# A change to a kernel

A Trainium2 kernel in Tile. Each change is traced through the code before it is run; then its result is given, and at the end why.

## The inputs

From the reference program:

~~~python
D_MODEL = 1024
BATCH = 1
SEQ = 512
DEPTH = 1
DEC_BATCH = 1
DEC_SEQ = 2048
PAST_LEN = 128
POOL_WINDOWS = (2, 4, 8, 16)
POOL_GROUPS = len(POOL_WINDOWS)
POOL_WIDTH = D_MODEL // 2
POOL_GROUP_DIM = POOL_WIDTH // POOL_GROUPS
N_HEADS = 8
QK_NOPE_DIM = 64
QK_ROPE_DIM = 32
QK_HEAD_DIM = QK_NOPE_DIM + QK_ROPE_DIM
V_HEAD_DIM = 64
Q_LORA_RANK = 256
KV_LORA_RANK = 128
ATTN_WIDTH = N_HEADS * V_HEAD_DIM
MIX_WIDTH = POOL_WIDTH + ATTN_WIDTH
IN_PROJ_WIDTH = POOL_WIDTH + Q_LORA_RANK + KV_LORA_RANK + QK_ROPE_DIM
Q_BLOCK = 128
ROPE_THETA = 10000.0
D_FF = 2816
CONV_WIDTH = 3
EPS = 1e-6
kernel_name = 'hymba_pool_mla_convffn_encoder'
_drawn_inputs = setup_inputs
def setup_inputs(seed: int = 0) -> dict:
    key = jax.random.key(seed)
    ks = jax.random.split(key, 20)
    f32 = jnp.float32
    def normal(k, shape, scale):
        return jax.random.normal(k, shape, f32) * scale
    def gain(k, shape):
        return 1.0 + 0.02 * jax.random.normal(k, shape, f32)
    return {
        'x_prompt': normal(ks[0], (BATCH, SEQ, D_MODEL), 1.0),
        'x_sample': normal(ks[1], (DEC_BATCH, DEC_SEQ, D_MODEL), 1.0),
        'norm_mix_g': gain(ks[2], (DEPTH, D_MODEL)),
        'w_in': normal(ks[3], (DEPTH, D_MODEL, IN_PROJ_WIDTH), D_MODEL ** -0.5),
        'q_norm_g': gain(ks[4], (DEPTH, Q_LORA_RANK)),
        'w_uq': normal(ks[5], (DEPTH, Q_LORA_RANK, N_HEADS * QK_HEAD_DIM), Q_LORA_RANK ** -0.5),
        'kv_norm_g': gain(ks[6], (DEPTH, KV_LORA_RANK)),
        'w_ukv': normal(ks[7], (DEPTH, KV_LORA_RANK, N_HEADS * (QK_NOPE_DIM + V_HEAD_DIM)), KV_LORA_RANK ** -0.5),
        'w_pool': normal(ks[8], (DEPTH, POOL_GROUPS, POOL_GROUP_DIM, POOL_GROUP_DIM), POOL_GROUP_DIM ** -0.5),
        'pool_scale': gain(ks[9], (DEPTH, POOL_WIDTH)),
        'w_out': normal(ks[10], (DEPTH, MIX_WIDTH, D_MODEL), MIX_WIDTH ** -0.5),
        'norm_ffn_g': gain(ks[11], (DEPTH, D_MODEL)),
        'w_up': normal(ks[12], (DEPTH, D_MODEL, 2 * D_FF), D_MODEL ** -0.5),
        'conv_w': normal(ks[13], (DEPTH, CONV_WIDTH, 2 * D_FF), CONV_WIDTH ** -0.5),
        'conv_b': normal(ks[14], (DEPTH, 2 * D_FF), 0.02),
        'w_down': normal(ks[15], (DEPTH, D_FF, D_MODEL), D_FF ** -0.5),
        'final_norm_g': gain(ks[16], (D_MODEL,)),
    }
def setup_inputs(seed=0):
    import zlib
    import numpy as np
    out = dict(_drawn_inputs(seed))
    spreads = {}
    factors = {'norm_mix_g': 4.712,
     'q_norm_g': 8.0,
     'kv_norm_g': 8.0,
     'pool_scale': 4.962,
     'norm_ffn_g': 13.149,
     'conv_b': 13.503,
     'final_norm_g': 8.164}
    for name, (base, spread) in spreads.items():
        noise = np.random.default_rng([zlib.crc32(name.encode()), seed]).standard_normal(out[name].shape)
        drawn = base * np.exp(spread * noise) if base else spread * noise
        out[name] = jnp.asarray(drawn.astype(out[name].dtype))
    for name, factor in factors.items():
        out[name] = (out[name] * factor).astype(out[name].dtype)
    return out
~~~

## The kernel

This version passes the check below. Parts that the changes do not touch are left out, as marked.

~~~python
import math
from contextlib import ExitStack
import numpy as np
import concourse.bass as bass
import concourse.tile as tile
from concourse import bass_isa, mybir
from concourse.masks import make_identity
from concourse._compat import with_exitstack
F16 = mybir.dt.float16
F32 = mybir.dt.float32
F32R = mybir.dt.float32r
I32 = mybir.dt.int32
AF = mybir.ActivationFunctionType
ALU = mybir.AluOpType
AX = mybir.AxisListType
PSUM = bass.MemoryType.PSUM
DRAM = bass.MemoryType.DRAM
P = 128
D = 1024
KT = D // P
POOL_W = 512
# ... lines 22 to 35 left out
LN_SHIFT = math.log(2.0 ** 14)
SCORE_SCALE = 1.0 / math.sqrt(QKD)
VW = 130
# ... lines 39 to 41 left out
def encoder(ctx, tc, ins, outs, seq_names=("x_prompt", "x_sample")):
# ... lines 43 to 46 left out
    for name, out in zip(seq_names, outs):
        s = ins[name].shape[1]
        seqs.append(dict(x=ins[name][0], y=out[0], S=s, base=base, name=name))
        base += s
    NTOK = base
    DFF = ins["w_down"].shape[1]
    NF = DFF // P
    cpool = ctx.enter_context(tc.tile_pool(name="const", bufs=1))
    dram = ctx.enter_context(tc.tile_pool(name="dram", bufs=1, space=DRAM))
    def tp(name, bufs, side="left", **kw):
        return tc.tile_pool(name=name, bufs=bufs, side=side, reuse_waits="tile", **kw)
    def small(shape, name, dt=F32, p=cpool, **kw):
        return p.tile(shape, dt, name=name, **kw)
    ident = small([P, P], "ident")
# ... lines 61 to 69 stand in the diff
        n_scale[0] += 1
        i = n_scale[0]
        if p is cpool:
            tags = [f"p2c{i}", f"p2s{i}", f"p2i{i}"]
        else:
            tags = ["p2c", f"p2s{n}", f"p2i{n}"]
        c = p.tile([P, n], F32, name=f"p2c{i}", tag=tags[0], bufs=bufs)
        s = p.tile([P, n], F32, name=f"p2s{i}", tag=tags[1], bufs=bufs)
        inv = p.tile([P, n], F32, name=f"p2i{i}", tag=tags[2], bufs=bufs)
        dve.tensor_scalar(out=c, in0=m, scalar1=1e-30, scalar2=1e30, op0=ALU.max, op1=ALU.min)
        dve.tensor_scalar(out=c.bitcast(I32), in0=c.bitcast(I32), scalar1=0x7F800000, scalar2=None,
                          op0=ALU.bitwise_and)
        dve.tensor_scalar(out=inv, in0=c, scalar1=pow2(1 - k), scalar2=None, op0=ALU.mult)
        dve.reciprocal(s, inv)
# ... lines 84 to 91 left out
    def recip(name, a, k=1.0, p=cpool):
        o = p.tile(list(a.shape), F32, name=name)
        if k != 1.0:
            dve.tensor_scalar(out=o, in0=a, scalar1=1.0 / k, scalar2=None, op0=ALU.mult)
            dve.reciprocal(o, o)
        else:
            dve.reciprocal(o, a)
        return o
    def split(hi, lo, src, scale=1.0):
        splits((hi, lo, src, scale))
    def splits(*parts):
        for hi, _, src, scale in parts:
            if isinstance(scale, float):
                act.activation(hi, src, AF.Copy, scale=scale)
            else:
                act.activation(hi, src, AF.Identity, scale=scale)
        for hi, lo, src, scale in parts:
            if isinstance(scale, float) and scale == 1.0:
                dve.tensor_tensor(out=lo, in0=src, in1=hi, op=ALU.subtract)
            else:
                dve.scalar_tensor_tensor(out=lo, in0=src, scalar=scale, in1=hi, op0=ALU.mult, op1=ALU.subtract)
    def scale_in_place(src, scale):
        dve.tensor_scalar(out=src, in0=src, scalar1=scale, scalar2=None, op0=ALU.mult)
    def split_by_pool(hi, lo, src, scale):
        if scale is not None:
            scale_in_place(src, scale)
        act.activation(hi, src, AF.Copy)
        pool.tensor_tensor(out=lo, in0=src, in1=hi, op=ALU.subtract)
    def rsqrt_steps(p, t, name):
        n = t.shape[-1]
        r = p.tile([P, n], F32, name=f"r_{name}", tag=f"rs_r{n}")
        pool.tensor_tensor(out=r, in0=t, in1=neg_half[:, :n], op=ALU.pow)
        yield r
# ... lines 125 to 128 left out
        yield r
# ... lines 130 to 154 left out
    def load_head(s, h):
        S = s["S"]
        i = 0 if s is seqs[0] else 1
# ... lines 158 to 167 left out
    gT = small([P, 23], "gT")
    ctab = small([P, 4, 2 * NF], "ctab")
    chunks = []
    for s in seqs:
        n = s["S"] // CT
        for c in range(n):
            chunks.append(dict(s=s, c=c, a0=c * CT, last=c == n - 1, id=f"{s['name'][2]}{c}"))
    NC = len(chunks)
    with tp("wA", 1) as wA, tp("pA", 2) as pA, tc.manual_schedule():
# ... lines 177 to 182 left out
        gs = small([P, 19], "gs")
        edge = wA.tile([P, 4, 2 * HALO], F32, name="edge")
        def load_x(k):
# ... lines 186 to 189 left out
            ch["xt"] = pA.tile([P, NT, D], F32, name=f"x_{ch['id']}", tag="xt")
# ... lines 191 to 198 left out
        def norm_sq(p, src, name, xn, steps=None):
            ssq = p.tile([P, NT], F32, name=f"ssq_{name}", tag="ssq")
            for t in range(NT):
                if steps:
                    next(steps)
                if xn is src:
# ... lines 205 to 207 left out
                act.activation(junk, src[:, t, :], AF.Square, accum_out=ssq[:, t:t + 1])
# ... lines 209 to 212 left out
        def norm_steps(p, src, name, xn, ssq, by_act=False):
            dve.tensor_scalar(out=ssq, in0=ssq, scalar1=1.0 / D, scalar2=EPS, op0=ALU.mult, op1=ALU.add)
            steps = rsqrt_steps(p, ssq, name)
            yield next(steps)
            r = next(steps)
            if by_act:
                dve.tensor_scalar(out=r, in0=r, scalar1=1024.0, scalar2=None, op0=ALU.mult)
                for t in range(NT):
                    act.activation(xn[:, t, :], src[:, t, :], AF.Identity, scale=r[:, t:t + 1])
# ... lines 222 to 227 left out
        def norm_T(ps, xn, hT, name, kp, g0):
            tpt = ps.tile([P, 2, CT], F32, name=f"tp_{name}{kp}", tag="mm" if ps is psM else "tp")
            for j in range(2):
                k = 2 * kp + j
                for t in range(NT):
                    pe.transpose(tpt[:, j, t * P:(t + 1) * P], xn[:, t, k * P:(k + 1) * P], ident)
# ... lines 234 to 240 left out
        raw = rawS_cm.enter_context(tp("rawS", 1, "right"))
# ... lines 242 to 245 left out
        w_uq_r = raw.tile([P, 2, H * QKD], F32, name="w_uq_r")
        w_ukv_r = raw.tile([P, H, 2, 64], F32, name="w_ukv_r")
        w_pl_r = raw.tile([P, 4, P], F32, name="w_pl_r")
        grow = raw.tile([23, P], F32, name="grow")
        crow = raw.tile([2 * NF, 4, P], F32, name="crow")
        am = raw.tile([P, 16], F32, name="am")
        amp = raw.tile([P, 8], F32, name="amp")
        amr = small([P, 16], "amr")
# ... lines 254 to 275 left out
        def amax(col, src, axis=AX.X, dst=None):
            d = am if dst is None else dst
            dve.tensor_reduce(d[:, col:col + 1], src, axis=axis, op=ALU.max, apply_absolute_value=True)
        def all_max(a, b):
            pool.partition_all_reduce(amr[:, a:b], am[:, a:b], channels=P, reduce_op=bass_isa.ReduceOp.max)
        gps = psL.tile([P, LATW], F32, name="gps", tag="lat")
        pe.transpose(gps[:, :23], grow, ident[:23, :23])
# ... lines 283 to 289 left out
        def w_lat_max(k):
            amax(k, w_lat_r[:, 2 * k:2 * k + 2, :], AX.XY, dst=amp)
# ... lines 292 to 316 left out
        def splits_lat():
            for kp in range(4):
# ... lines 319 to 321 left out
                if kp in (2, 3):
                    yield
# ... lines 324 to 329 left out
        amax(4, w_up_r[:, 0:2, :], AX.XY, dst=amp)
        for _ in rows:
            pass
        amax(5, w_up_r[:, 2:4, :], AX.XY, dst=amp)
        rawL_cm.close()
        def lat(k, ts, hook=None):
# ... lines 336 to 341 left out
            for t in ts:
# ... lines 343 to 346 left out
                ch["lps"].append(lp)
# ... lines 348 to 354 left out
            for t in ts:
                lp = ch["lps"][t]
                for j, (c0, c1) in enumerate(((0, QL), (QL, QL + KVL))):
                    junk = pA.tile([P, D], F32, name=f"junkl_{ch['id']}{t}{j}", tag="junk", bufs=1)
                    act.activation(junk[:, c0:c1], lp[:, c0:c1], AF.Square,
# ... lines 360 to 362 left out
        def lat_norm(k):
# ... lines 364 to 370 left out
            for t in range(NT):
                lp = ch["lps"][t]
                act.activation(latn[:, t, 0:QL], lp[:, 0:QL], AF.Identity, scale=r2[:, 2 * t:2 * t + 1])
                act.activation(latn[:, t, QL:QL + KVL], lp[:, QL:QL + KVL], AF.Identity,
                               scale=r2[:, 2 * t + 1:2 * t + 2])
# ... lines 376 to 384 left out
            pool.tensor_tensor(out=krr[:, :, 0:16], in0=krr[:, :, 0:16], in1=kt_[:, :, 0:16], op=ALU.subtract)
            pool.tensor_tensor(out=krr[:, :, 16:32], in0=krr[:, :, 16:32], in1=kt_[:, :, 16:32], op=ALU.add)
            ch["krr"] = krr
        def split_up(a, b):
            for k in range(a, b):
                hi, lo = (w_in_s[:, k, i, 0:POOL_W] for i in range(2))
                if k % 2:
                    split_by_pool(hi, lo, w_up_r[:, k, :], None)
                else:
                    split(hi, lo, w_up_r[:, k, :], swu[:, 0:1])
# ... lines 395 to 398 left out
        for k in range(2, 4):
            amax(4 + k, w_up_r[:, 2 * k:2 * k + 2, :], AX.XY, dst=amp)
# ... lines 401 to 408 left out
        for k in range(4):
            pe.transpose(cps[:, k, :], crow[:, k, :], ident[:2 * NF, :2 * NF])
# ... lines 411 to 415 left out
        uzc = small([P, NT, 2], "uzc")
        uzo = small([P, NT, 2], "uzo")
# ... lines 418 to 427 left out
        def upool(k, m):
# ... lines 429 to 442 left out
            if j == 1:
                act.activation(u[:, 2 * mp:2 * mp + 2, HALO:HALO + CT], ups, AF.Copy, scale=pow2(-21))
        def lat_T(k, part):
            ch = chunks[k]
            id_, latn, s, a0 = ch["id"], ch["latn"], ch["s"], ch["a0"]
            if part == 0:
                ch["lT"] = pA2.tile([P, 3, 2, CT], F16, name=f"lT_{id_}", tag="lT", bufs=2)
            lT = ch["lT"]
            t_ = psA.tile([P, 2, CT], F32, name=f"tl_{id_}{part}", tag="tp")
            if part == 0:
                for j in range(2):
                    for t in range(NT):
                        pe.transpose(t_[:, j, t * P:(t + 1) * P], latn[:, t, j * P:(j + 1) * P], ident)
# ... lines 456 to 458 left out
            for t in range(NT):
                pe.transpose(t_[:, 0, t * P:(t + 1) * P], latn[:, t, QL:QL + KVL], ident)
                pe.transpose(t_[:RD, 1, t * P:(t + 1) * P], ch["krr"][:, t, :], ident)
# ... lines 462 to 464 left out
        def keys_values(k, part):
            ch = chunks[k]
            id_, lT, s, a0 = ch["id"], ch["lT"], ch["s"], ch["a0"]
            if part == 0:
# ... lines 469 to 485 left out
        def queries(k):
# ... lines 487 to 503 left out
            dve.tensor_tensor(out=qa, in0=qps, in1=ch["rc"][:, 0:1, :].to_broadcast([P, 2, CT]), op=ALU.mult)
# ... lines 505 to 514 left out
        def pool_sums(k, u, eng):
            ch = chunks[k]
            c, last, id_ = ch["c"], ch["last"], ch["id"]
            W = CT + 2 * HALO
            bufs_ = [pA2.tile([P, 4, W], F32, name=f"s{id_}_{j}", tag=f"s{j}", bufs=1) for j in range(2)]
            cur, lo, hi = u, 0, W
            for lev in range(4):
                nxt = bufs_[lev % 2]
                if lev == 0:
                    lo += 1
                    x, y = cur[:, lev:, lo - 1:hi - 1], cur[:, lev:, lo:hi]
                else:
                    d = 2 ** (lev - 1)
                    lo, hi = lo + d, hi - d
                    x, y = cur[:, lev:, lo - d:hi - d], cur[:, lev:, lo + d:hi + d]
                eng.tensor_tensor(out=nxt[:, lev:, lo:hi], in0=x, in1=y, op=ALU.add)
                cur = nxt
                yield
            mid = slice(HALO, HALO + CT)
            es = []
            for cond, a, e in ((c == 0, 0, 0), (last, CT - HALO, HALO)):
                if cond:
                    for j in range(2):
# ... lines 538 to 540 left out
                        es.append((j, a, tmp))
            for g, w in enumerate(WINDOWS):
                sm = bufs_[g % 2][:, g, mid]
                dve.scalar_tensor_tensor(out=sm, in0=sm, scalar=1.0 / w, in1=u[:, g, mid],
                                         op0=ALU.mult, op1=ALU.subtract)
                yield
            for j, a, tmp in es:
                dve.tensor_tensor(out=bufs_[j][:, j::2, HALO + a:2 * HALO + a], in0=tmp,
                                  in1=u[:, j::2, HALO + a:2 * HALO + a], op=ALU.subtract)
            pls = pA2.tile([P, 2, 4, CT], F16, name=f"pls_{id_}", tag="pls", bufs=1)
            ch["pls"] = pls
            for j in range(2):
                split(pls[:, 0, j::2, :], pls[:, 1, j::2, :], bufs_[j][:, j::2, mid])
                yield
# ... lines 555 to 566 left out
        def halo(k):
# ... lines 568 to 571 left out
            else:
# ... lines 573 to 575 left out
                to_sum.append(k - 1)
            if ch["last"]:
                dve.memset(u[:, :, CT + HALO:CT + 2 * HALO], 0.0)
                to_sum.append(k)
        to_sum, to_mix = [], []
        cur_sum = [None]
        def sums(n=99):
            for _ in range(n):
                if cur_sum[0] is None:
# ... lines 585 to 589 left out
                if next(g, 1) == 1:
                    cur_sum[0] = None
                    to_mix.append(x)
# ... lines 593 to 599 left out
        amax(6, w_ukv_r[:, :, 0, :], AX.XY)
        amax(7, w_ukv_r[:, :, 1, :], AX.XY)
        amax(8, uq_v[:, :, :, 0:ND], AX.XYZ)
        amax(9, uq_v[:, :, :, ND:QKD], AX.XYZ)
        amax(10, w_pl_r, AX.XY)
# ... lines 605 to 611 left out
        qm = small([P, 1], "qm")
# ... lines 613 to 623 left out
        def split_uq(k):
            src = uq_v[:, k]
            hi, lo = (w_uq_s[:, k, i, :] for i in range(2))
            split(v(hi, 0, 512, ND), v(lo, 0, 512, ND), src[:, :, 0:ND], swq[:, 0:1])
            splits(*((v(hi, c, c + P, HR), v(lo, c, c + P, HR), src[:, :, r:r + HR], swqb[:, 0:1])
# ... lines 629 to 665 left out
        cs = recip("cs", qk_f, SCORE_SCALE)
        iswp = recip("iswp", swp)
        rho = small([P, 4], "rho")
# ... lines 669 to 717 left out
        lat_T(k, 1)
        keys_values(k - 1, 1)
        sums(4)
        sums()
        keys_values(k, 0)
        keys_values(k, 1)
        queries(k)
        mix()
        psA_cm.close()
    wC = out_ctx.enter_context(tp("wC", 1))
    w_o = wC.tile([P, 9, D], F32, name="w_o")
    iswo = wC.tile([P, 1], F32, name="iswo")
# ... lines 730 to 736 stand in the diff
            nc.sync.dma_start(w_o[:, m + 1, :], wo[:, m, :])
            yield
        for m in range(8):
            f = rho[:, m:m + 1] if m < 4 else ikv[:, 0:1]
            dve.tensor_copy(f2[:, m:m + 1], f)
            yield
            for hf in range(2):
                dve.tensor_reduce(am2[:, 2 * m + hf:2 * m + hf + 1], w_o[:, m + 1, hf * 512:hf * 512 + 512], axis=AX.X,
                                  op=ALU.max, apply_absolute_value=True)
                yield
            am_ = am2[:, 2 * m:2 * m + 2]
# ... lines 748 to 756 stand in the diff
        yield
        for m in range(2):
            yield from split_w_out(m, 4)
    def split_w_out(m, n=2):
        w = D // n
        for j in range(n):
            c = slice(j * w, j * w + w)
            split(w_o_part(m, 0)[:, c], w_o_part(m, 1)[:, c], w_o[:, m + 1, c], f2[:, m:m + 1])
            yield
    pCa = out_ctx.enter_context(tp("pCa", 2))
    psS_cm = ExitStack()
    psS = psS_cm.enter_context(tp("psS", 6, space=PSUM))
# ... lines 769 to 777 left out
    def c_oT(k, mp, n=2, ps=None):
# ... lines 779 to 785 left out
        if ps is None:
            ps = psY.tile([P, 2, CT], F32, name=f"tpo_{id_}{mp}", tag="tp")
        m0 = mp * n
        for j in range(n):
            for t in range(NT):
                pe.transpose(ps[:, j, t * P:(t + 1) * P], ch["ot"][:, t, (m0 + j) * P:(m0 + j + 1) * P], ident)
        split(mat[:, 0, m0:m0 + n, :], mat[:, 1, m0:m0 + n, :], ps)
    def c_mm(ch, t, nn, m, ps):
        for i, (a, b) in enumerate(THREE):
            pe.matmul(ps, ch["mpt" if m < 4 else "mat"][:, a, m % 4, t * P:(t + 1) * P],
                      w_o_part(m, b)[:, nn * 512:(nn + 1) * 512],
                      start=m == 0 and i == 0, stop=m == 7 and i == 2)
    with tp("pB", 2) as pB, tp("psX", 1, "right", space=PSUM) as psX, \
         tp("psT", 1, "right", space=PSUM) as psT, tc.manual_schedule():
        kq[1] = pB
        ones_f = pB.tile([P, 256], F32, name="ones_f", tag="mr2")
        dve.memset(ones_f, 1.0)
        ones2 = pB.tile([P, P], F32R, name="ones2", bufs=1)
# ... lines 804 to 809 stand in the diff
            nkt = S // P
            nq = min(2, nkt) if nkt <= 4 else 1
            w = nq * P
            assert nkt * w <= 2048
            n = 512 // w
            banks = [(t, min(t + n, nkt)) for t in range(0, nkt, n)]
            ne = min(3, len(banks))
            for h in range(H):
                for q0 in range(0, S, w):
                    units.append(dict(s=s, h=h, q0=q0, nq=nq, w=w, nkt=nkt, banks=banks, early=range(ne),
                                      late=range(ne, len(banks)), first=q0 == 0, st={}))
        heads = [(s, h) for s in seqs for h in range(H)]
        state = {}
        nbank = [0]
        def bank(name):
            nbank[0] += 1
            return (psS if nbank[0] % 7 else psT).tile([P, 512], F32, name=name, tag="st")
        def st_scores(i, b):
            u = units[i]
            s, h, w = u["s"], u["h"], u["w"]
            if u["first"] and b == 0:
                j = [x for x in range(len(heads)) if heads[x][0] is s and heads[x][1] == h][0]
# ... lines 832 to 834 left out
            st = u["st"][b] = bank(f"st_{i}_{b}")
            t0, t1 = u["banks"][b]
            for t in range(t0, t1):
                for n, (x, y) in enumerate(THREE):
                    pe.matmul(st[:, (t - t0) * w:(t - t0 + 1) * w], kt[:, x, t * P:(t + 1) * P],
                              qt[:, y, u["q0"]:u["q0"] + w], start=n == 0 and t == t0, stop=n == 2,
                              skip_group_check=True)
        def st_max(i, b):
            u = units[i]
            w = u["w"]
            t0, t1 = u["banks"][b]
            st = u["st"][b]
            if t1 - t0 == 4:
                if b == 0:
                    u["mx3"] = pB.tile([P, P, 3], F32, name=f"mx3_{i}", tag="mx3")
                if b == 3:
                    u["mx2"] = pB.tile([P, P], F32, name=f"mx2_{i}", tag="mx2")
                dve.tensor_reduce(u["mx2"] if b == 3 else u["mx3"][:, :, b], st.rearrange("p (t q) -> p q t", q=w),
                                  axis=AX.X, op=ALU.max)
            elif b:
                for t in range(2):
                    dve.tensor_tensor(out=u["mx"][:, :w], in0=st[:, t * w:(t + 1) * w], in1=u["mx"][:, :w], op=ALU.max)
            else:
                u["mx"] = pB.tile([P, 256], F32, name=f"mx_{i}", tag="mx")
                dve.tensor_reduce(u["mx"][:, :w], st[:, :(t1 - t0) * w].rearrange("p (t q) -> p q t", q=w), axis=AX.X,
                                  op=ALU.max)
        def st_fold(i):
            u = units[i]
# ... lines 863 to 883 stand in the diff
            nq = u["nq"]
            mc = pB.tile([P, 2], F32, name=f"mc_{i}", tag="mc")
            m = mc[:, 0:nq]
            dve.tensor_reduce(m, u["xp"].rearrange("p (j k) -> p j k", j=nq), axis=AX.X, op=ALU.max)
            hi, lo = p3[:, 0:nq, :, 0], p3[:, 0:nq, :, 1]
            mb = m.rearrange("p (j o) -> p j o", o=1).to_broadcast([P, nq, 4])
# ... lines 890 to 905 stand in the diff
            w = u["w"]
            t0, t1 = u["banks"][b]
            n = t1 - t0
            r = slice(32 * b, 32 * b + 2)
            pe.matmul(u["st"][b][:, :n * w].rearrange("p (t q) -> p t q", q=w), ones2[r, :],
                      u["mr"][r, :w].rearrange("p (o q) -> p o q", o=1).to_broadcast([2, n, w]), start=False,
                      stop=True, skip_group_check=True, tile_position=(32 * b, 0))
        def cols(u, b):
            t0, t1 = u["banks"][b]
            return slice(t0 * u["w"], t1 * u["w"])
        def st_exp(i, b):
            u = units[i]
# ... lines 918 to 934 stand in the diff
        def st_lo(i, b):
            u = units[i]
            c = cols(u, b)
            pool.tensor_tensor(out=u["pl"][:, c], in0=u["pf"][:, c], in1=u["ph"][:, c], op=ALU.subtract)
        def st_pv(i, part):
# ... lines 940 to 946 stand in the diff
            jobs = [(j, t) for j in range(nq) for t in range(nkt)]
            n = len(jobs)
            parts = PARTS
            for j, t in jobs[parts[part] * n // 16:parts[part + 1] * n // 16]:
                c0 = t * w + j * P
                pe.matmul(op[:, j, 0:129], u["ph"][:, c0:c0 + P], V[:, k0 + t, h, 0:129], start=t == 0, stop=False)
                pe.matmul(op[:, j, 64:129], u["pl"][:, c0:c0 + P], V[:, k0 + t, h, 64:129], start=False,
                          stop=t == nkt - 1)
        def st_out(i):
            u = units[i]
            s, h, nq, op = u["s"], u["h"], u["nq"], u["op"]
            qi = u["q0"] // P
            grp = qi // 4
            key = ("t", s["base"], h, grp)
            if key not in state:
                state[key] = pB.tile([P, 4, VW], F32, name=f"t_{i}", tag="tacc")
            tt = state[key]
            act.activation(tt[:, qi % 4:qi % 4 + nq, 0:129], op[:, 0:nq, 0:129], AF.Copy)
            if (qi + nq) % 4 == 0 or (qi + nq) * P == s["S"]:
                n = qi % 4 + nq
                pool.tensor_tensor(out=tt[:, :n, 64:128], in0=tt[:, :n, 64:128], in1=tt[:, :n, 0:64], op=ALU.add)
        def st_out2(i):
            u = units[i]
            s, h, nq = u["s"], u["h"], u["nq"]
            qi = u["q0"] // P
            grp = qi // 4
            tt = state["t", s["base"], h, grp]
            if (qi + nq) % 4 == 0 or (qi + nq) * P == s["S"]:
                n = qi % 4 + nq
                ri = pB.tile([P, 4], F32, name=f"ri_{i}", tag="ri")
                dve.reciprocal(ri[:, :n], tt[:, :n, 128])
                okey = ("o", s["base"], h // 2, grp)
                if h % 2 == 0:
                    state[okey] = pB.tile([P, 4, P], F32, name=f"o_{i}", tag="opair", bufs=5)
                ot = state[okey]
                b0 = (h % 2) * 64
                dve.tensor_tensor(out=ot[:, :n, b0:b0 + 64], in0=tt[:, :n, 64:128],
                                   in1=ri[:, :n].rearrange("p (n o) -> p n o", o=1).to_broadcast([P, n, 64]), op=ALU.mult)
                if h % 2 == 1:
                    r0 = grp * 512
# ... lines 987 to 995 stand in the diff
                if (t, nn) not in ps_first:
                    ps_first[t, nn] = psS.tile([P, 512], F32, name=f"ps_C0{t}{nn}", tag="st")
                c_mm(chunks[0], t, nn, m, ps_first[t, nn])
        def run(fn, k, *a):
            if 0 <= k < NU:
                fn(k, *a)
        def some(fn, k, bs):
            if 0 <= k < NU:
                for b in bs:
                    if b < len(units[k]["banks"]):
                        fn(k, b)
# ... lines 1007 to 1029 stand in the diff
            l3=lambda i: some(st_lo, i, [3]),
# ... lines 1031 to 1043 stand in the diff
            for x in order.split():
                step[x](i)
            if i >= NU // 4 and i % 4 in (0, 1):
                next(prep, None)
            if i == NU - 8:
                for _ in prep:
                    pass
# ... lines 1051 to 1072 stand in the diff
    ups, downs = [x[0] for x in blocks], [x[1] for x in blocks]
    CMAX = 512
    BMAX = max(sum(n for _, _, n in b) for b in downs)
    NCH = max(len(b) for b in ups + downs)
    NTM = CMAX // P
    PIECES = [(p0, min(8, NF - p0)) for p0 in range(0, NF, 8)]
    w_up = ins["w_up"][0].rearrange("(k p) f -> p k f", p=P)
    w_dn = ins["w_down"][0].rearrange("(f p) d -> p f d", p=P)
    ffn_ctx = ExitStack()
    pW = ffn_ctx.enter_context(tp("pW", 3, "right"))
    pE = ffn_ctx.enter_context(tp("pE", 2, "right"))
    pH = ffn_ctx.enter_context(tp("pH", NCH, "right"))
# ... lines 1085 to 1096 left out
    def load_h2(bi, ci):
# ... lines 1098 to 1107 left out
        h2.append((t.rearrange("p (k r) t -> p k r t", r=2)[:, :, :, a - a0:hi - a0], hi - a, a == 0, last))
# ... lines 1109 to 1113 left out
    def load_up(bi, f):
        raws = []
        for side in range(2):
            col = f + side * NF
            wr = pW.tile([P, KT, P], F32, name=f"wr_{bi}_{f}_{side}", tag="wr")
            nc.sync.dma_start(wr, w_up[:, :, col * P:(col + 1) * P])
            raws.append(wr)
# ... lines 1121 to 1123 left out
    def prep_up(bi, f, raws, ws):
        if bi == 0:
            am = pE.tile([P, 2], F32, name=f"wam_{f}", tag="wam")
            for side, wr in enumerate(raws):
                dve.tensor_reduce(am[:, side:side + 1], wr, axis=AX.XY, op=ALU.max, apply_absolute_value=True)
            ar = pE.tile([P, 2], F32, name=f"war_{f}", tag="war")
            pool.partition_all_reduce(ar, am, channels=P, reduce_op=bass_isa.ReduceOp.max)
            yield
            sc, inv = pow2_scale(ar, 15, p=pE)
            dve.tensor_copy(sF2[:, :, f], sc)
            for side in range(2):
                c = cw2[:, :, side, f:f + 1]
                dve.tensor_scalar(out=c, in0=c, scalar1=inv[:, side:side + 1], scalar2=None, op0=ALU.mult)
        for side, wr in enumerate(raws):
            col = f + side * NF
            w = pW.tile([P, KT, 2, P], F16, name=f"ws_{bi}_{f}_{side}", tag="ws", bufs=4)
            split(w[:, :, 0, :], w[:, :, 1, :], wr, sF[:, col:col + 1])
            ws.append(w)
            yield
    def up_chunk(bi, f, ci, ws, h2, gm, hook=None):
# ... lines 1144 to 1146 left out
        for side in range(2):
            col = f + side * NF
            ps = psU_[0].tile([P, 512], F32, name=f"up_{bi}_{f}_{ci}_{side}", tag="u")
            m = 0
            for k in range(KT):
                if hook and (side, k) == (0, 2):
                    hook()
                for x, y in THREE:
                    pe.matmul(ps[:, :ncol], ws[side][:, k, x, :], ht[:, k, y, :ncol],
                              start=m == 0, stop=m == 3 * KT - 1)
                    m += 1
            c = pE.tile([P, CMAX], F32, name=f"c_{bi}_{f}_{ci}_{side}", tag=f"c{side}",
                        bufs=2 if side == 0 else NCH + 1)
            act.activation(c[:, :n], ps[:, :n], AF.Identity, scale=cw[:, 1, col:col + 1], bias=ctab[:, 3, col:col + 1])
# ... lines 1161 to 1171 left out
            cc.append(c)
# ... lines 1173 to 1175 left out
        dve.tensor_reduce(gm[:, ci:ci + 1], gf[:, :n], axis=AX.X, op=ALU.max, apply_absolute_value=True)
        return gf
    def up_scale(bi, f, gm):
        gmx = pE.tile([P, 1], F32, name=f"gmx_{bi}_{f}", tag="gmx")
        dve.tensor_reduce(gmx, gm[:, :len(ups[bi])], axis=AX.X, op=ALU.max)
# ... lines 1181 to 1191 left out
    def g_scale(bi, nm, f0, f1, rr):
        imx = pE.tile([P, 1], F32, name=f"imx{nm}_{bi}", tag="imx")
        dve.tensor_reduce(imx, invG[:, f0:f1], axis=AX.X, op=ALU.max)
        imr = pE.tile([P, 1], F32, name=f"imr{nm}_{bi}", tag=f"imr{nm}")
        pool.partition_all_reduce(imr, imx, channels=P, reduce_op=bass_isa.ReduceOp.max)
        sM = pE.tile([P, 1], F32, name=f"sM{nm}_{bi}", tag="sM")
        dve.reciprocal(sM, imr)
        dve.tensor_scalar(out=rr[:, f0:f1], in0=invG[:, f0:f1], scalar1=sM[:, 0:1], scalar2=None, op0=ALU.mult)
        return imr
    def load_down(bi, d):
        raws = []
        for pi, (p0, pn) in enumerate(PIECES):
            wr = pW.tile([P, 8, P], F32, name=f"wd_{bi}_{d}_{pi}", tag="wr")
            nc.sync.dma_start(wr[:, :pn, :], w_dn[:, p0:p0 + pn, d * P:(d + 1) * P])
            raws.append(wr)
        return raws
    def max_down(d, raws):
        am = pE.tile([P, 4], F32, name=f"dam_{d}", tag="dam")
        for pi, (p0, pn) in enumerate(PIECES):
            dve.tensor_reduce(am[:, pi:pi + 1], raws[pi][:, :pn, :], axis=AX.XY, op=ALU.max, apply_absolute_value=True)
        am1 = pE.tile([P, 1], F32, name=f"dam1_{d}", tag="dam1")
        dve.tensor_reduce(am1, am[:, :len(PIECES)], axis=AX.X, op=ALU.max)
        ar = pE.tile([P, 1], F32, name=f"dar_{d}", tag="dar")
        pool.partition_all_reduce(ar, am1, channels=P, reduce_op=bass_isa.ReduceOp.max)
# ... lines 1216 to 1220 left out
    def split_down(bi, d, raws, rr, f0, f1, out):
        if f0 >= f1:
            return
        fs = pE.tile([P, NF], F32, name=f"fs_{bi}_{d}_{f0}", tag="fs")
        dve.tensor_scalar(out=fs[:, f0:f1], in0=rr[:, f0:f1], scalar1=sD[:, d:d + 1], scalar2=None, op0=ALU.mult)
        for f in range(f0, f1):
            pi, fi = divmod(f, 8)
            if fi == 0:
                out.append(pW.tile([P, 8, 2, P], F16, name=f"wds_{bi}_{d}_{pi}", tag="ws", bufs=4))
            w = out[pi]
            split(w[:, fi, 0, :], w[:, fi, 1, :], raws[pi][:, fi, :], fs[:, f:f + 1])
    def down_mm(bi, d, ci, w, f0, f1, acc, hooks=()):
        s, a, n = downs[bi][ci]
        o = sum(x[2] for x in downs[bi][:ci])
        for f in range(f0, f1):
            part = int(f == NF - 1)
            if f in (0, NF - 1):
                acc[part] = psU_[0].tile([P, 512], F32, name=f"dn{part}_{bi}_{d}_{ci}", tag="u")
            if f in hooks:
                run_post()
            for x, y in THREE:
                pe.matmul(acc[part][:, :n], w[f // 8][:, f % 8, x, :], G_[0][:, f, y, o:o + n],
                          start=f in (0, NF - 1) and (x, y) == (0, 0), stop=f >= NF - 2 and (x, y) == (1, 0))
    def down_sum(bi, d, ci, acc, ysc):
        n = downs[bi][ci][2]
        yt = pE.tile([P, CMAX], F32, name=f"yt_{bi}_{d}_{ci}", tag="c0")
        act.activation(yt[:, :n], acc[0][:, :n], AF.Identity, scale=ysc[0][:, 0:1])
# ... lines 1248 to 1250 left out
    def down_post(bi, d, ci, yt, ys, ssq):
        nt = downs[bi][ci][2] // P
        yp = psY.tile([P, 4, P], F32, name=f"yp_{bi}_{d}_{ci}", tag="tp")
        for t in range(nt):
            pe.transpose(yp[:, t, :], yt[:, t * P:(t + 1) * P], ident)
        dst = ys[ci][:, :nt, d * P:(d + 1) * P]
        dve.tensor_tensor(out=dst, in0=yp[:, :nt, :], in1=dst, op=ALU.add)
        for t in range(nt):
            act.activation(yp[:, t, :], ys[ci][:, t, d * P:(d + 1) * P], AF.Square, accum_out=ssq[ci][:, t, d:d + 1])
# ... lines 1260 to 1263 left out
    def gained(y, d, eng):
        g = fng[:, d * P:(d + 1) * P].rearrange("p (o c) -> p o c", o=1).to_broadcast([P, y.shape[1], P])
        eng.tensor_tensor(out=y, in0=y, in1=g, op=ALU.mult)
# ... lines 1267 to 1273 left out
    def final_norm(bi, ci, ys, ssq):
# ... lines 1275 to 1278 left out
        dve.tensor_reduce(sq[:, :nt], ssq[ci][:, :nt, :], axis=AX.X, op=ALU.add)
# ... lines 1280 to 1282 left out
        parts = 2 if end else 1
        w = D // parts
        for t in range(nt):
            for j in range(parts):
                c = slice(j * w, j * w + w)
                y = ys[ci][:, t, c]
                if t % 2:
                    act.activation(y, y, AF.Identity, scale=r[:, t:t + 1])
# ... lines 1291 to 1294 left out
    with tp("pC", 2) as pC, tc.manual_schedule():
        dve.tensor_scalar(out=i2, in0=sg2, scalar1=1024.0, scalar2=None, op0=ALU.mult)
        dve.reciprocal(i2, i2)
# ... lines 1298 to 1307 left out
        def c_add(ch, t, ps):
            xt = ch["xt"]
            for nn in range(2):
                c = slice(nn * 512, (nn + 1) * 512)
                dve.scalar_tensor_tensor(out=xt[:, t, c], in0=ps[t, nn], scalar=iswo[:, 0:1], in1=xt[:, t, c],
                                         op0=ALU.mult, op1=ALU.add)
        def c_norm(k):
# ... lines 1315 to 1324 left out
            for t in range(NT):
# ... lines 1326 to 1328 left out
                act.activation(rows[:, t, :, 0, :], x, AF.Copy)
                pool.tensor_tensor(out=rows[:, t, :, 1, :], in0=x, in1=rows[:, t, :, 0, :], op=ALU.subtract)
                nc.sync.dma_start(s["h2"][a0 + t * P:a0 + (t + 1) * P, :], rows[:, t].rearrange("p k r c -> p (k r c)"))
        gB = pC.tile([P, D], F32, name="gB", bufs=1)
        nc.scalar.dma_start(gB, ins["norm_ffn_g"].to_broadcast([P, D]))
        c_load(0)
        c_load(1)
        for k in range(NC):
# ... lines 1337 to 1347 left out
            else:
                pss = {(t, nn): psS.tile([P, 512], F32, name=f"ps_C{k}{t}{nn}", tag="st")
# ... lines 1350 to 1352 left out
                for t in range(NT):
                    for nn in range(2):
                        for m in range(8):
                            if m % 4 == 0:
# ... lines 1357 to 1359 left out
                                if k == NC - 2 and sl == 2:
                                    prep = prep_up(0, 0, raws, nxt)
                                if k == NC - 2 and sl % 2 == 0:
                                    next(prep, None)
# ... lines 1364 to 1379 left out
    with tp("pG", 1) as pG, tc.manual_schedule():
        G_[0] = pG.tile([P, NF, 2, BMAX], F16, name="G")
        fng = pG.tile([P, D], F32, name="fng")
        nc.scalar.dma_start(fng, ins["final_norm_g"].rearrange("(o d) -> o d", o=1).to_broadcast([P, D]))
# ... lines 1384 to 1386 left out
        for bi, (up, dn) in enumerate(blocks):
            nb = len(up)
            rr = pE.tile([P, NF], F32, name=f"rr_{bi}", tag="rr")
            for f in range(NF):
# ... lines 1391 to 1399 left out
                prep = iter(()) if last else prep_up(bi, f + 1, raws, nxt)
                if gfs:
                    next(prep, None)
                for ci in range(len(gfs), nb):
                    gfs.append(up_chunk(bi, f, ci, ws, h2, gm, run_post))
                    if bi and f == 0 and ci == 0:
                        raws = load_up(bi, 1)
                        prep = prep_up(bi, 1, raws, nxt)
                        continue
                    if not last:
                        run_all(prep)
                        continue
                    if ci == 0:
                        imA = g_scale(bi, "A", 0, NF - 1, rr)
# ... lines 1414 to 1421 left out
                run_all(prep)
# ... lines 1423 to 1426 left out
            imB = g_scale(bi, "B", NF - 1, NF, rr)
# ... lines 1428 to 1433 left out
            for ci, (s, a, n) in enumerate(dn):
                t = pH.tile([P, NTM, D], F32, name=f"y_{bi}_{ci}", tag="hy")
                nc.sync.dma_start(t[:, :n // P, :], s["x1"][a:a + n, :].rearrange("(t p) d -> p t d", p=P))
                ys.append(t)
                ssq.append(pE.tile([P, NTM, KT], F32, name=f"ssq_{bi}_{ci}", tag=f"fssq{ci}", bufs=1))
            h2.clear()
            for d in range(KT):
                w, dws = dws, []
                ysc = []
                for nm, im in (("A", imA), ("B", imB)):
                    y_ = pE.tile([P, 1], F32, name=f"ysc{nm}_{bi}_{d}", tag=f"ysc{nm}")
                    dve.tensor_tensor(out=y_, in0=isD[:, d:d + 1], in1=im, op=ALU.mult)
                    ysc.append(y_)
# ... lines 1447 to 1449 left out
                elif bi + 1 < len(blocks):
                    raws = load_up(bi + 1, 0)
                    nxt = []
                    prep = prep_up(bi + 1, 0, raws, nxt)
                accs = [{} for _ in dn]
                for ci in range(nb):
                    if d == 0 and ci == 0 and nb > 1:
                        cuts = sorted({0, min(16, NF - 1), NF - 1, NF})
                        for f0, f1 in zip(cuts, cuts[1:]):
                            for cj in range(2):
                                if (f1, cj) != (NF, 1):
                                    down_mm(bi, d, cj, w, f0, f1, accs[cj])
# ... lines 1462 to 1471 left out
                    if not more and bi + 1 < len(blocks) and ci == min(1, nb - 1):
                        next(prep, None)
# ... lines 1474 to 1479 left out
                    if mids:
                        post.append((bi, d, ci, down_sum(bi, d, ci, accs[ci], ysc), ys, ssq))
                    if more and bi == 0 and ci == 0 and d > 0:
                        ar = max_down(d + 1, raws)
                    if not mids:
                        if more:
                            split_down(bi, d + 1, raws, rr, 8, min(16, NF), dws)
                        elif bi + 1 < len(blocks):
                            run_all(prep)
                        post.append((bi, d, ci, down_sum(bi, d, ci, accs[ci], ysc), ys, ssq))
# ... lines 1490 to 1493 left out
def ffn_blocks(seqs):
# ... lines 1495 to 1497 left out
    for runs in ([(b, 0, h), (a, 0, a["S"])], [(b, h, b["S"] - h)]):
        up, down = [], []
        for s, t, n in runs:
            end = t + n
            x = t
            while x < end:
                m = end - x if end - x <= 511 or (end == s["S"] and end - x == 512) else 511
                up.append((s, x, m))
                x += m
            down += [(s, x, min(512, end - x)) for x in range(t, end, 512)]
        blocks.append((up, down))
    return blocks
def shape_constants(S):
# ... lines 1511 to 1514 left out
    row = np.concatenate([cos, sin], axis=1).reshape(S // P, P, RD).transpose(1, 0, 2)
    col = np.stack([np.tile(cos.T, (H, 1)), np.tile(sin.T, (H, 1))], axis=1) * np.float32(2.0 ** -20)
# ... lines 1517 to 1541 left out
~~~

## The check

Each version is built for the chip and then run in the instruction-level simulator with its race detector on. The run must end, and the outputs must be finite and agree with the reference within bounds. A version can fail by a data race, a semaphore race, a deadlock, NaN or inf, wrong values, a read of memory that it has not written, or a refusal by the build. The simulator fills memory that was never written with NaN and refuses most reads of bytes that still belong to an earlier tile. Tile gives a tile its slot at its first write; tiles of one tag take their slots in the order in which the code first writes them, while other ready work may be reordered; a deadlock over slots is found when the kernel is built.

## Change 1, to the kernel above

~~~diff
--- before.py
+++ after.py
@@ -61,9 +61,7 @@
     make_identity(nc, ident)
     neg_half = small([P, 16], "neg_half")
     dve.memset(neg_half, -0.5)
-    ln_shift = small([P, 1], "ln_shift")
-    dve.memset(ln_shift, LN_SHIFT)
-    act.activation(small([P, 1], "warm"), ln_shift, AF.Square)
+    act.activation(small([P, 1], "warm"), neg_half[:, 0:1], AF.Square)
     n_scale = [0]
     def pow2_scale(m, k, p=cpool, bufs=None):
         n = m.shape[-1]
@@ -730,7 +728,7 @@
     f2 = wC.tile([P, 8], F32, name="f2")
     def w_o_part(m, part):
         return w_o[:, m, part * 512:part * 512 + 512].bitcast(F16)
-    def prep_w_out(raw):
+    def prep_w_out(raw, side):
         am2 = raw.tile([P, 17], F32, name="am2", bufs=1)
         wo = ins["w_out"][0].rearrange("(k p) n -> p k n", p=P)
         for m in range(8):
@@ -748,9 +746,16 @@
             dve.tensor_scalar(out=am_, in0=am_, scalar1=f2[:, m:m + 1], scalar2=None, op0=ALU.mult)
         dve.tensor_reduce(am2[:, 16:17], am2[:, 0:16], axis=AX.X, op=ALU.max, apply_absolute_value=True)
         yield
+        pm = side()[0:1, 256:384]
+        pe.matmul(pm, am2[:, 16:17], ident, is_transpose=True, start=False, stop=True, skip_group_check=True)
+        m1 = raw.tile([1, 1], F32, name="m1", bufs=1)
+        dve.tensor_reduce(m1, pm, axis=AX.X, op=ALU.max)
+        yield
+        pm = side()[:, 256:257]
+        pe.matmul(pm, m1.to_broadcast([1, P]), ident[:1, :1], is_transpose=True, start=False, stop=True,
+                  skip_group_check=True)
         amr2 = raw.tile([P, 1], F32, name="amr2", bufs=1)
-        pool.partition_all_reduce(amr2, am2[:, 16:17], channels=P, reduce_op=bass_isa.ReduceOp.max)
-        yield
+        dve.tensor_copy(amr2, pm)
         swo, swo_i = pow2_scale(amr2, 15)
         dve.tensor_copy(iswo, swo_i)
         dve.tensor_scalar(out=f2, in0=f2, scalar1=swo[:, 0:1], scalar2=None, op0=ALU.mult)
@@ -804,6 +809,9 @@
         dve.tensor_copy(ones2, ones_f[:, 0:P])
         p3 = pB.tile([P, 2, 4, 32], F32, name="p3", bufs=1)
         dve.memset(p3, 0.0)
+        shift = pB.tile([P, 1], F32, name="shift", bufs=1)
+        dve.reciprocal(shift, cs)
+        dve.tensor_scalar(out=shift, in0=shift, scalar1=LN_SHIFT, scalar2=None, op0=ALU.mult)
         units = []
         for s in seqs:
             S = s["S"]
@@ -863,21 +871,15 @@
             if len(u["banks"]) == 4:
                 u["mx"] = pB.tile([P, 256], F32, name=f"mx_{i}", tag="mx")
                 dve.tensor_reduce(u["mx"][:, 0:P], u["mx3"], axis=AX.X, op=ALU.max)
-        def side_tile(i):
-            if ("x", i) not in state:
-                state["x", i] = psX.tile([P, 512], F32, name=f"x_{i}", tag="x")
-            return state["x", i]
         def st_T(i):
             u = units[i]
+            x = state["x", i] = psX.tile([P, 512], F32, name=f"x_{i}", tag="x")
             parts = [u["mx"][:, j * P:(j + 1) * P] for j in range(u["nq"])]
             if u["nq"] == 1:
-                if i > LAG and units[i - 1 - LAG]["nq"] > 1:
-                    dve.tensor_tensor(out=parts[0], in0=parts[0], in1=u["mx2"], op=ALU.max)
-                else:
-                    parts.append(u["mx2"])
-            xp = u["xp"] = side_tile(i - 1)[:, 512 - len(parts) * P:]
+                parts.append(u["mx2"])
+            u["xp"], u["mrp"] = x[:, 0:256], x[:, 512 - u["w"]:]
             for j, part in enumerate(parts):
-                pe.matmul(xp[:, j * P:(j + 1) * P], part, ident, is_transpose=True, start=True, stop=True,
+                pe.matmul(u["xp"][:, j * P:(j + 1) * P], part, ident, is_transpose=True, start=j == 0, stop=True,
                           skip_group_check=True)
         def st_redT(i):
             u = units[i]
@@ -890,16 +892,16 @@
             dve.tensor_scalar(out=hi.bitcast(I32), in0=mb.bitcast(I32), scalar1=-4096, scalar2=None,
                               op0=ALU.bitwise_and)
             for j in range(nq):
-                dve.tensor_scalar(out=lo[:, j], in0=mb[:, j], scalar1=p3[:, j, 0, 0:1], scalar2=None,
-                                  op0=ALU.subtract)
+                dve.tensor_scalar(out=lo[:, j], in0=mb[:, j], scalar1=p3[:, j, 0, 0:1], scalar2=shift[:, 0:1],
+                                  op0=ALU.subtract, op1=ALU.subtract)
         def st_rep(i):
             u = units[i]
             nq, w = u["nq"], u["w"]
             for j in range(nq):
-                pe.matmul(u["xp"][:, j * P:(j + 1) * P], p3[:, j].rearrange("p a b -> p (a b)"), ident,
-                          is_transpose=True, start=True, stop=True, skip_group_check=True)
+                pe.matmul(u["mrp"][:, j * P:(j + 1) * P], p3[:, j].rearrange("p a b -> p (a b)"), ident,
+                          is_transpose=True, start=False, stop=True, skip_group_check=True)
             mr = pB.tile([P, 256], F32R, name=f"mr2_{i}", tag="mr2")
-            act.activation(mr[:, :w], u["xp"][:, :w], AF.Copy, scale=-1.0)
+            act.activation(mr[:, :w], u["mrp"][:, :w], AF.Copy, scale=-1.0)
             u["mr"] = mr
         def st_r1(i, b):
             u = units[i]
@@ -918,17 +920,16 @@
             if b == 0:
                 u["pf"] = pB.tile([P, 2048], F32, name=f"pf_{i}", tag="pf")
             c = cols(u, b)
-            act.activation(u["pf"][:, c], u["st"][b][:, :c.stop - c.start], AF.Exp, bias=ln_shift[:, 0:1],
-                           scale=cs[:, 0:1])
-        def st_hi(i, b):
+            act.activation(u["pf"][:, c], u["st"][b][:, :c.stop - c.start], AF.Exp, scale=cs[:, 0:1])
+        def st_hi(i, b, n=1, eng=None):
             u = units[i]
             if "ph" not in u:
                 u["ph"] = pB.tile([P, 2048], F16, name=f"ph_{i}", tag="ph", bufs=3)
                 u["pl"] = pB.tile([P, 2048], F16, name=f"pl_{i}", tag="pl", bufs=3)
-            c = cols(u, b)
-            if len(u["banks"]) == 4:
-                c = slice(c.start, cols(u, b + 1).stop)
-            if b:
+            if b >= len(u["banks"]):
+                return
+            c = slice(cols(u, b).start, cols(u, b + n - 1).stop)
+            if eng is dve:
                 dve.tensor_copy(u["ph"][:, c], u["pf"][:, c])
             else:
                 act.activation(u["ph"][:, c], u["pf"][:, c], AF.Copy)
@@ -940,7 +941,7 @@
             u = units[i]
             s, h, nq, nkt, w = u["s"], u["h"], u["nq"], u["nkt"], u["w"]
             if part == 0:
-                op = side_tile(i + LAG) if units[min(i + LAG + 1, NU - 1)]["nq"] == 1 else bank(f"op_{i}")
+                op = state["x", i + 2] if i + 2 < NU else bank(f"op_{i}")
                 u["op"] = op[:, :2 * 129].rearrange("p (j c) -> p j c", j=2)
             op = u["op"]
             k0 = s["base"] // P
@@ -987,9 +988,8 @@
                     nc.sync.dma_start(s["ma"][r0:r0 + n * P, (h // 2) * P:(h // 2 + 1) * P]
                                       .rearrange("(t p) c -> p t c", p=P), ot[:, :n, :])
         NU = len(units)
-        prep = prep_w_out(pB)
-        LAG = 2
-        PARTS = [0, 10, 16]
+        prep = prep_w_out(pB, lambda: state["x", max(k for n, k in (x for x in state if x[0] == "x"))])
+        PARTS = [0, 8, 16]
         ps_first = {}
         def c_mm2(t, m):
             for nn in range(2):
@@ -1007,23 +1007,26 @@
         step = dict(
             r=lambda i: some(st_r1, i, range(4)),
             e=lambda i: some(st_exp, i, range(4)),
-            A=lambda i: run(st_pv, i - LAG, 0),
-            P=lambda i: run(st_pv, i - LAG, 1),
+            e0=lambda i: some(st_exp, i, range(3)),
+            e1=lambda i: some(st_exp, i, [3]),
+            A=lambda i: run(st_pv, i - 1, 0),
+            B=lambda i: run(st_pv, i - 2, 1),
             L=lambda i: some(st_scores, i + 1, [3]),
             a=lambda i: some(st_scores, i + 2, [0]),
             b=lambda i: some(st_scores, i + 2, [1]),
             c=lambda i: some(st_scores, i + 2, [2]),
             t=lambda i: some(st_scores, i + 3, [0]),
             u=lambda i: some(st_scores, i + 3, [1]),
-            v=lambda i: some(st_max, i + 3, [0]),
-            w=lambda i: some(st_max, i + 3, [1]),
             M=lambda i: some(st_max, i + 1, [3]),
             x=lambda i: some(st_max, i + 2, [0]),
             y=lambda i: some(st_max, i + 2, [1]),
             z=lambda i: some(st_max, i + 2, [2]),
             F=lambda i: run(st_fold, i + 2),
-            h=lambda i: run(st_hi, i, 0),
-            f=lambda i: run(st_hi, i, len(units[i]["banks"]) // 2) if i >= 0 else None,
+            h0=lambda i: run(st_hi, i, 0),
+            h1=lambda i: run(st_hi, i, 1),
+            f1=lambda i: run(st_hi, i, 1, 1, dve),
+            f2=lambda i: run(st_hi, i, 2, 1, dve),
+            f3=lambda i: run(st_hi, i, 3, 1, dve),
             l0=lambda i: some(st_lo, i, [0]),
             l1=lambda i: some(st_lo, i, [1]),
             l2=lambda i: some(st_lo, i, [2]),
@@ -1031,13 +1034,13 @@
             T=lambda i: run(st_T, i + 1),
             d=lambda i: run(st_redT, i + 1),
             R=lambda i: run(st_rep, i + 1),
-            o=lambda i: run(st_out, i - LAG),
-            q=lambda i: run(st_out2, i - LAG - 1))
-        START = ["a b x y", "a b T d t x u y R", "r e T d t R x y u f l1 h l0",
-                 "r e T d t R x y u f l1 h l0", "r e T d A P R x y f l1 h l0 o q"]
-        ORDER2 = "r e A P o T d a b x R f l1 y h q l0 c z F"
-        TURN = "r e A L a P M x T d o b h f R y l0 l1 c z F q"
-        ORDER = "r e A L a P M x T d o b h R y l0 l1 c z F f l2 l3 q"
+            o=lambda i: run(st_out, i - 2),
+            q=lambda i: run(st_out2, i - 3))
+        START = ["a b x y", "a b T d t x u y R", "r e T d t R x y u f1 l1 h0 l0",
+                 "r e T d t R x y u f1 l1 h0 l0 A", "r e B o T d R x y f1 l1 h0 l0 A"]
+        ORDER2 = "r e B o T d a b x R f1 l1 y h0 A q l0 c z F"
+        TURN = "r e B o L a M x T d b h0 f1 R y l0 l1 A c z F q"
+        ORDER = "r e0 B L o e1 a M f2 T d b c h0 R h1 l2 l0 l1 A x y z F f3 l3 q"
         for i in range(-2, NU):
             now, then = (units[min(max(k, 0), NU - 1)]["nq"] for k in (i, i + 1))
             order = START[i + 2] if i + 2 < len(START) else ORDER if now == 1 else TURN if then == 1 else ORDER2
@@ -1051,22 +1054,21 @@
                 c_load_m(0)
                 c_load_m(1)
         todo = [(0, 0), (0, 1), (1, 0), (1, 1), (0, 2), (1, 2), (0, 3), (1, 3)]
-        for i in range(NU, NU + LAG):
-            for part in range(2):
-                run(st_pv, i - LAG, part)
-            run(st_out2, i - LAG - 1)
-            run(st_out, i - LAG)
-            m = i - NU
+        st_pv(NU - 2, 1)
+        st_pv(NU - 1, 0)
+        st_out(NU - 2)
+        st_pv(NU - 1, 1)
+        st_out(NU - 1)
+        for m in range(2):
             if m == 1:
                 for mp in range(2):
                     c_oT(0, mp, 2, psS.tile([P, 512], F32, name=f"tpo_C0{mp}", tag="st")
                          .rearrange("p (m t) -> p m t", m=2))
-            if m == LAG - 1:
                 st_out2(NU - 1)
             for x in range(3 * m + 2, 3 * m + 5):
                 list(split_w_out(x))
-            for t, m in todo[:4]:
-                c_mm2(t, m)
+            for t, k in todo[:4]:
+                c_mm2(t, k)
             del todo[:4]
     mix_ctx.close()
     blocks = ffn_blocks(seqs)
~~~

### Trace

1. The diff, hunk by hunk.
 - `ln_shift` is removed; the warm-up activation reads `neg_half[:, 0:1]`.
 - `prep_w_out` takes `side`. The Pool all-reduce becomes two PE transposes into columns 256:384 of an "x" bank, with new tiles `m1` and `amr2`.
 - New `shift` tile in `pB`, equal to LN_SHIFT/cs.
 - `st_T` allocates `x_{i}` itself; `xp` is columns 0:256, `mrp` is the last `w` columns.
 - `st_redT` subtracts `shift`; `st_rep` writes `mrp` with `start=False`; `st_exp` drops its bias.
 - `st_hi` takes a bank count and an engine.
 - `st_pv` puts `op` in `state["x", i + 2]`, or in a `bank` for the last two units; `PARTS` becomes [0, 8, 16].
 - The step table, the orders and the tail change.

2. Units. S=512 gives nkt=4, nq=2, w=256 and two banks: 2 units × 8 heads = units 0..15. S=2048 gives nq=1, w=128 and four banks: units 16..143, so NU=144. START covers i=-2..2, ORDER2 3..14, TURN 15, ORDER 16..143.

3. Does the start read anything unwritten? i=-2 makes and maxes the scores of unit 0. i=-1 runs `T d ... R` for unit 0, so `mr` exists before `r` at i=0. i=1 runs `T` for unit 2, making `x_2`, then `A` runs `st_pv(0, 0)`, which looks up `state["x", 2]`. i=2 starts with `B o` for unit 0. Every lookup finds its key.

4. Can the single "x" slot deadlock? `x_{i+1}` is first written by `T` of iteration i. The last users of `x_i` are `B` (`st_pv(i-2, 1)`) and `o` (`st_out(i-2)`) in iteration i, or `prep` at the end of iteration i-1. START[4], ORDER2, TURN and ORDER all put `B` and `o` before `T`. Every release precedes the claim in the code, so no cycle arises.

5. Score banks: 6 in `psS` plus 1 in `psT`, rotating, so allocation n reuses n-7. In ORDER, (i+1,3) reuses (i,0), and (i+2,0), (i+2,1) reuse (i,1), (i,2), all freed by `e0`; (i+2,2) reuses (i,3), and `e1` stands before `c`. At i=14, (16,0)=32 reuses 25, of unit 12. At i=15, (17,1)=37 reuses 30=(15,0), after `e`. In the start, (3,1)=7 reuses (0,0), after `e` at i=0. Since `op` no longer draws from the rotation before i=143, the count stays exact.

6. Written bits in an x bank. The first transpose of `st_T` has `start=j == 0`; the Trainium skill's PSUM page says that clears the bits of the whole bank on the written quadrants, here all four. The second transpose (128:256) and `mrp` (256:512, or 384:512) then find clear bits and overwrite. These are fp32 transposes, so that page's rule that narrow transposes clear bits regardless does not apply.

7. Does `op` corrupt `mrp`? `op` spans 258 columns and so touches columns 256 and 257 of `mrp` when nq=2. `A` stands after `R` in every order that has it, and the activation reading `mrp` precedes it in the code, so the tracked dependency orders the write after the read. `d` has read `xp` by then too.

8. Split accumulation. For nq=2, n=8: part 0 is exactly j=0 and part 1 exactly j=1, whose `start` clears bits of a finished j=0 but not its data. For nq=1, part 0 is t=0..7 and part 1 is t=8..15 without a start; the bits must survive from `A` to the next iteration's `B`. Between them only `prep` can write this bank, with `start=False` at columns 256 and above. The partial sum in 0:129 is kept.

9. `prep` timing. Calls fall at i=36, 37, 40, 41, ... Eight loading yields, 24 in the second loop and one after the reduce make call 33 at i=100; the first transpose is call 34 at i=101 (`x_102`), the second call 35 at i=104 (`x_105`). They are different tiles. In each the bits beyond column 129 were cleared except `mrp` at 384:512, hence overwrite. Quadrant-wide bits set by the one-row output matter to nobody, because the next tile starts with a clear.

10. Operands of these transposes: `am2[:, 16:17]` is [128,1] against `ident`, giving [1,128]; `m1` broadcast is [1,128] against `ident[:1, :1]`, giving [128,1]. Shapes match and all is fp32. DVE reads one PSUM input. The Trainium skill does not forbid a step of 0 in the stationary operand. DVE reads beside PE writes share the bank within one tile, which Tile serialises.

11. Is `side`'s scan of `state` safe? Printed keys are tuples, and only "x" pairs are unpacked. Lines 832 to 834 are left out, so keys added there are unseen.

12. The shift algebra. `lo` = m - hi - shift, `mr` = -(hi, lo), so the bank holds st - m + LN_SHIFT/cs, and Exp with scale cs gives exp(cs(st-m)+LN_SHIFT) as before. Does a large `lo` in F32R lose accuracy? All four copies of a query's `lo` are equal, so any rounding is one factor per query and divides out with column 128. Both pointer scalars are fp32. `cs` is written before `pB` opens; its producer's shape is not printed, and its use as the one scale for every key implies uniform values.

13. `st_hi`. ORDER: `f2` creates `ph` and `pl`, then `h0`, `h1`, `f3` cover the rest; `l2 l0 l1 l3` each follow their own copy. START, ORDER2 and TURN cover banks 0 and 1. `ph` with bufs=3: unit i reuses that of i-3, whose `B` ran at i-1. `mx2` from `M` and `mx` from the previous iteration's `F` precede `T`.

14. The tail. i=143 runs `B` and `o` for 141 and `A` for 142 in a `bank`. Afterwards come 142 part 1, 143 part 0, `st_out` of 142, 143 part 1 and `st_out` of 143. `st_out2` of 141 and 142 is dropped; qi=13 and 14 fail its condition, so nothing is lost, and 143 is still called. `psS` then takes four `ps_first` and two `tpo` tiles, with `op_142` already released. `split_w_out` still covers 2..7.

15. Forecast. No fault was found. The riskiest new access is `prep`'s transpose into a bank with an open accumulation between `A` and `B`; `start=False` at columns 256 and up, with `skip_group_check=True`, closes it. Residual doubt is a builder objection to that interleaving or to the broadcast operand. The version should pass.

Verdict before the run: it passes the check (chance of passing: 80 in 100).

### Result

The version passed the check. It also gave the right result on a Trainium2 chip.

## Why change 1 passed

A near version deadlocked:

~~~text
DeadlockException: Deadlock detected!
Tile pm_16065 (needed by I-16066, InstMatmult from kernel.py::750) is waiting for a slot of tag 'st' of pool 'psS' (bufs=6); all of that tag's slots are held by st_102_0_15857, st_102_2_15895, st_102_3_15966, st_103_0_15982, st_103_1_16007, st_103_2_16020.
If the tiles on a line above must be live at the same time, raise bufs= for their tag or give some of them another tag.
  line 1541, in kernel: nc = build(arrays)
  line 1534, in build: with tile.TileContext(nc) as tc:
~~~

From that version to this one:

~~~diff
--- before.py
+++ after.py
@@ -729,5 +729,5 @@
     def w_o_part(m, part):
         return w_o[:, m, part * 512:part * 512 + 512].bitcast(F16)
-    def prep_w_out(raw, bank):
+    def prep_w_out(raw, side):
         am2 = raw.tile([P, 17], F32, name="am2", bufs=1)
         wo = ins["w_out"][0].rearrange("(k p) n -> p k n", p=P)
@@ -747,14 +747,14 @@
         dve.tensor_reduce(am2[:, 16:17], am2[:, 0:16], axis=AX.X, op=ALU.max, apply_absolute_value=True)
         yield
-        pm = bank("pm")
-        pe.transpose(pm[0:1, 0:P], am2[:, 16:17], ident)
+        pm = side()[0:1, 256:384]
+        pe.matmul(pm, am2[:, 16:17], ident, is_transpose=True, start=False, stop=True, skip_group_check=True)
+        m1 = raw.tile([1, 1], F32, name="m1", bufs=1)
+        dve.tensor_reduce(m1, pm, axis=AX.X, op=ALU.max)
         yield
-        m1 = raw.tile([1, 1], F32, name="m1", bufs=1)
-        dve.tensor_reduce(m1, pm[0:1, 0:P], axis=AX.X, op=ALU.max)
-        yield
-        pe.transpose(pm[:, 0:1], m1.to_broadcast([1, P]), ident[:1, :1])
-        yield
+        pm = side()[:, 256:257]
+        pe.matmul(pm, m1.to_broadcast([1, P]), ident[:1, :1], is_transpose=True, start=False, stop=True,
+                  skip_group_check=True)
         amr2 = raw.tile([P, 1], F32, name="amr2", bufs=1)
-        dve.tensor_copy(amr2, pm[:, 0:1])
+        dve.tensor_copy(amr2, pm)
         swo, swo_i = pow2_scale(amr2, 15)
         dve.tensor_copy(iswo, swo_i)
@@ -989,5 +989,5 @@
                                       .rearrange("(t p) c -> p t c", p=P), ot[:, :n, :])
         NU = len(units)
-        prep = prep_w_out(pB, bank)
+        prep = prep_w_out(pB, lambda: state["x", max(k for n, k in (x for x in state if x[0] == "x"))])
         PARTS = [0, 8, 16]
         ps_first = {}
~~~

The code decides where the two added transposes can find PSUM. `ORDER` fills every score bank: at the end of trip 101 all four banks of unit 102 and three of unit 103 hold scores that the max steps have read but the exp steps have not. `psS` has six slots and `psT` one, so seven are full.

`prep_w_out` reaches its first transpose on call 34, at i=101. The near version took `pm = bank("pm")`, an eighth tile. The message shows it: `pm_16065` waits for `psS` while six slots belong to units 102 and 103; `st_102_1`, missing from the list, is by count the one in `psT`. Those banks are released only by the `r`, `e0` and `e1` steps of trip 102 (unit 102) and trip 103 (unit 103), coded after that transpose, and their `r` matmuls come later on the same PE.

Here `pm = side()[0:1, 256:384]` draws no slot: it lands in `x_102`, already live. The cost is an open sum: `A` has left unit 100 half accumulated in columns 0:129. The write stays clear of those columns, and `start=False` leaves their bits set. The Trainium skill's PSUM page states that a `first_mm` write clears the bits of the whole bank on the written quadrants; a start on this one-row write would make `B` overwrite the partial sum on partitions 0 to 31 (not run).

The trace in hindsight. The forecast was right. Steps 5 and 9 decided it: seven score banks in full rotation, and the added transposes placed in the x banks at i=101 and i=104. The near message, naming units 102 and 103, agrees with the call count.

Step 9 is false in "were cleared except `mrp` at 384:512". `A` follows `R` and precedes `prep`, and its t=0 matmul has `start=t == 0`, which clears the whole bank again; only columns 0:129 have bits set then. The conclusion, overwrite, stands. Step 1 is false in calling `amr2` new: its tile line is unchanged context in the diff, and only `m1` is new. Step 3 is false in that i=2 starts with `B o`: `START[4]` runs `r e` first. Neither affects the forecast.

The pass settles the doubts about the builder accepting the interleaving and the broadcast operand. Step 11's unseen keys and step 12's unprinted `cs` shape rested on left-out lines.

To carry over. When a change adds a matmul output to a software-pipelined loop, count the PSUM tiles live at the trip where it is issued; if it borrows a live bank instead, check its columns and that its start flag does not clear the bits of an open sum there.
